# A change to a kernel

A Trainium2 kernel in raw Bass. Each change is traced through the code before it is run; then its result is given, and at the end why.

## The inputs

From the reference program:

~~~python
D_MODEL = 2048
BATCH = 1
SEQ = 256
DEPTH = 2
N_MIXERS = 2
FOX_HEADS = 16
FOX_HEAD_DIM = D_MODEL // FOX_HEADS
RET_HEADS = 8
RET_QK_DIM = D_MODEL // RET_HEADS
RET_V_DIM = 2 * RET_QK_DIM
D_FF = 4 * D_MODEL
Q_BLOCK = 128
RET_CHUNK = 128
RMS_EPS = 1e-6
ROPE_BASE = 10000.0
N_FOX = (DEPTH + 1) // 2
N_RET = DEPTH // 2
kernel_name = "fox_retnet_hybrid_trunk"
_drawn_inputs = setup_inputs
def setup_inputs(seed: int = 0) -> dict:
    key = jax.random.key(seed)
    ks = jax.random.split(key, 24)
    D = D_MODEL
    def w(k, shape, fan_in):
        return jax.random.normal(k, shape, jnp.float32) * (fan_in ** -0.5)
    def gain(k, shape):
        return 1.0 + 0.05 * jax.random.normal(k, shape, jnp.float32)
    fd = FOX_HEADS * FOX_HEAD_DIM
    rk = RET_HEADS * RET_QK_DIM
    rv = RET_HEADS * RET_V_DIM
    return {
        "x": jax.random.normal(ks[0], (BATCH, SEQ, D), jnp.float32),
        "fox_norm": gain(ks[1], (N_FOX, D)),
        "fox_wq": w(ks[2], (N_FOX, D, fd), D),
        "fox_wk": w(ks[3], (N_FOX, D, fd), D),
        "fox_wv": w(ks[4], (N_FOX, D, fd), D),
        "fox_wf": w(ks[5], (N_FOX, D, FOX_HEADS), D),
        "fox_bf": jax.random.uniform(ks[6], (N_FOX, FOX_HEADS), jnp.float32, 1.0, 5.0),
        "fox_wo": w(ks[7], (N_FOX, fd, D), fd),
        "ret_norm": gain(ks[8], (N_RET, D)),
        "ret_wq": w(ks[9], (N_RET, D, rk), D),
        "ret_wk": w(ks[10], (N_RET, D, rk), D),
        "ret_wv": w(ks[11], (N_RET, D, rv), D),
        "ret_wg": w(ks[12], (N_RET, D, rv), D),
        "ret_gn": gain(ks[13], (N_RET, rv)),
        "ret_wo": w(ks[14], (N_RET, rv, D), rv),
        "mlp_norm": gain(ks[15], (DEPTH, D)),
        "mlp_up": w(ks[16], (DEPTH, D, D_FF), D),
        "mlp_down": w(ks[17], (DEPTH, D_FF, D), D_FF),
        "final_norm": gain(ks[18], (D,)),
    }
def setup_inputs(seed=0):
    import zlib
    import numpy as np
    out = dict(_drawn_inputs(seed))
    spreads = {}
    factors = {'ret_gn': 3.155}
    for name, (base, spread) in spreads.items():
        noise = np.random.default_rng([zlib.crc32(name.encode()), seed]).standard_normal(out[name].shape)
        drawn = base * np.exp(spread * noise) if base else spread * noise
        out[name] = __import__('jax').numpy.asarray(drawn.astype(out[name].dtype))
    for name, factor in factors.items():
        out[name] = (out[name] * factor).astype(out[name].dtype)
    return out
~~~

## The kernel

This version passes the check below. Parts that the changes do not touch are left out, as marked.

~~~python
from contextlib import ExitStack
import concourse.bass as bass
from concourse import mybir
from concourse.alu_op_type import AluOpType as ALU
F32 = mybir.dt.float32
F32R = mybir.dt.float32r
ACT = mybir.ActivationFunctionType
AX_X = mybir.AxisListType.X
P = 128
D = 2048
S = 256
TOKS = S // P
NB = 512
KT = D // P
PER_SLOT = 2
SLOTS = KT // PER_SLOT
SW = PER_SLOT * NB
RAW = 4
QUADS = D // NB
FOX_HEADS, FOX_DIM = 16, 128
HPG = NB // FOX_DIM
GROUPS = FOX_HEADS // HPG
RET_HEADS, RET_QK, RET_V = 8, 256, 512
RET_HALF = RET_HEADS // 2
D_FF = 8192
SUPER = D_FF // D
EPS = 1e-6
MASKED = -3e38
# ... lines 29 to 34 stand in the diff
C_COS = C_MASK + 3 * P
# ... lines 36 to 40 left out
class Tally:
    def __init__(self, *names):
        self.base = dict.fromkeys(names, 0)
        self.off = dict.fromkeys(names, 0)
    def __call__(self, name, more=0):
        base, off = self.base[name], self.off[name] + more
        return off if isinstance(base, int) and base == 0 else base + off
    def up(self, name, by=1):
        self.off[name] += by
    def loop(self, eng, n, body, **per_round):
        before, start = dict(self.base), dict(self.off)
        with eng.Fori(0, n) as i:
            for k, d in per_round.items():
                self.base[k] = i * d + before[k]
            body(i)
        moved = {k: self.off[k] - start[k] for k in self.off if self.off[k] != start[k]}
        assert moved == per_round, (moved, per_round)
        for k, d in per_round.items():
            self.base[k] = before[k]
            self.off[k] = start[k] + n * d
def build_trunk(nc, x, w_stream, gain_t, gains, gn, wf, bf, consts, decay, out):
    with ExitStack() as ctx:
        def sb(name, cols, dt=F32, parts=P):
            return ctx.enter_context(nc.sbuf_tensor(name, [parts, cols], dt))
        def sem(name):
            return ctx.enter_context(nc.semaphore(name))
# ... lines 67 to 74 stand in the diff
        gain = sb("gain", D)
        gain_cols = sb("gain_cols", KT)
        stage = [sb(f"stage{t}", NB) for t in range(TOKS)]
        evac = [sb(f"evac{t}", NB) for t in range(TOKS)]
        wf_split = sb("wf_split", max(WF_COLS + P - 2 * FOX_HEADS, 6 * P), F32R)
# ... lines 80 to 88 left out
        at = [0]
# ... lines 90 to 95 left out
        inv_ms = cols(TOKS)
# ... lines 97 to 115 left out
        gate_rows = scratch[0:2 * FOX_HEADS, 4352:4352 + S]
# ... lines 117 to 123 stand in the diff
        decay_t = cut(3456, 384)
# ... lines 125 to 130 stand in the diff
        tr = [bank(f"tr{t}") for t in range(TOKS)]
        sc = [bank(f"sc{b}") for b in range(2)]
        mix = [bank(f"mix{b}") for b in range(2)]
        raw_in = [sem(f"raw_in{r}") for r in range(RAW)]
        hi_made = sem("hi_made")
        lo_made = sem("lo_made")
        w_used = sem("w_used")
        acc_done = pair("acc_done")
        acc_out = pair("acc_out")
        staged = pair("staged")
        tr_done = pair("tr_done")
        tr_hi = pair("tr_hi")
        tr_out = pair("tr_out")
# ... lines 144 to 151 left out
        squared = sem("squared")
# ... lines 153 to 165 left out
        inner_made = sem("inner_made")
        v_hi_made = pair("v_hi_made")
        mixed = sem("mixed")
        gsq, gmean_made, groot_made, grstd_made = (sem(n) for n in (
# ... lines 170 to 175 stand in the diff
            if not (isinstance(value, int) and value <= 0):
                eng.wait_ge(s, value)
# ... lines 178 to 218 left out
        def _(pool):
            pool.memset(wf_split[:, WF_COLS:].bitcast(F32), 0.0).then_inc(zeros_set, 1)
# ... lines 221 to 227 stand in the diff
                for t in range(TOKS):
                    wait(pool, staged[t], last_use[n])
                pool.dma_start(gain[:, :], gains[n]).then_inc(gain_in, 16)
            pool.wait_ge(lo_made, SLOTS)
# ... lines 232 to 239 stand in the diff
                pool.dma_start(decay_t, decay[bass.ds(T("head"), 1)].rearrange("o p n -> (o p) n")
                               ).then_inc(table_in, 16)
                pool.dma_start(gn_t, gn[bass.ds(T("head"), 1)].rearrange("o p n -> (o p) n")
# ... lines 243 to 287 stand in the diff
                wait(pe, tr_out[tok], T(f"tr{tok}"))
                for j in range(NB // P):
                    m = pe.transpose(tr[tok][:, j * P:(j + 1) * P], stage[tok][:, j * P:(j + 1) * P], ident)
                m.then_inc(tr_done[tok], 1)
                T.up(f"tr{tok}")
            def run_block(lhs, mid0=None, mid1=None, fresh=False):
# ... lines 294 to 306 stand in the diff
                pe.wait_ge(x0_in[n] if tok == 0 else x1_in, 16)
                wait(pe, tr_out[n % 2], T(f"tr{n % 2}"))
# ... lines 309 to 317 left out
            def forget_gate():
                pe.wait_ge(wf_made, 1)
                pe.wait_ge(zeros_set, 2)
# ... lines 321 to 330 stand in the diff
                rows = 2 * FOX_HEADS
# ... lines 332 to 359 left out
            def transpose_probs(j):
                b = mix[j % 2]
                pe.wait_ge(probs_made, T("group") * HPG + (j + 1))
                if j >= 2:
                    pe.wait_ge(pT_out, T("group") * HPG + (j - 1))
                for part in range(3):
# ... lines 366 to 372 stand in the diff
                    v_cols = slice(j * FOX_DIM, (j + 1) * FOX_DIM)
                    o = tr[tok][:, j * P:(j + 1) * P]
# ... lines 375 to 389 left out
            def v_block():
# ... lines 391 to 407 left out
                T.up("group")
# ... lines 409 to 415 stand in the diff
            batch_of_x(1, 0)
# ... lines 417 to 423 left out
            product(xT, 0, 4, 8, fresh="by quads")
            product(xT, 1, 4, 7, fresh="by quads")
# ... lines 426 to 432 stand in the diff
                turn_gate()
            def group_and_k(i):
                run_block(xT, k_pending, q_own_and_cum)
                v_block()
                run_block(xT, mix_pending, k_own)
# ... lines 438 to 468 stand in the diff
                    pe.wait_ge(tr_out[t], T(f"tr{t}"))
                q = [qkT[:, dd * S:(dd + 1) * S] for dd in range(2)]
# ... lines 471 to 476 left out
                T.up("ret_head")
# ... lines 478 to 484 stand in the diff
                    pe.matmul(mix[t][:, :], inner_hi[:, c], v_lo[v_t], start=False, stop=False)
# ... lines 486 to 492 left out
            def ret_head(i):
                ret_v_and_gate(i)
# ... lines 495 to 540 stand in the diff
                act.activation(evac[tok][:, :], h[:, bass.ds(quad * NB + tok * D, NB)], ACT.Square,
                               accum_out=sumsq[:, bass.ds(quad + tok * QUADS, 1)]).then_inc(squared, 1)
# ... lines 543 to 549 left out
            def x_hi(tok, n):
                T.up(f"tr{n % 2}")
# ... lines 552 to 559 stand in the diff
            x_hi(0, 1)
# ... lines 561 to 586 left out
            def proj(scale, dst):
                acc_to(0, stage[0][:, :], ACT.Copy, factor(0, scale))
                split(0, 2)
                batch_qk(0, dst)
# ... lines 591 to 597 stand in the diff
                b, p = 2 * (j % 2), probs[j % 2]
# ... lines 599 to 605 left out
            def q_and_v(g):
# ... lines 607 to 615 left out
                probs_T(2)
# ... lines 617 to 629 stand in the diff
            act.wait_ge(norm_made, 1)
            proj(rstd, kT)
            act.wait_ge(gate_zed, 1)
# ... lines 633 to 687 stand in the diff
                    act.wait_ge(norm_made, 4)
                    for n in range(QUADS // 2, QUADS):
                        c = y[:, D + n * NB:D + (n + 1) * NB]
                        act.activation(c, c, ACT.Copy, scale=rstd_tok[:, 1:2]).then_inc(scaled_act, 1)
# ... lines 692 to 697 left out
            def ret_head(i):
# ... lines 699 to 701 left out
# ... lines 702 to 718 stand in the diff
                act.wait_ge(gmean_made, T("ret_head", 1))
# ... lines 720 to 739 stand in the diff
                dve.wait_ge(dve_step, T("step"))
            def split(first, last, block0=False):
                for s in range(first, last):
                    dve.wait_ge(hi_made, s + 1 if block0 else T("block") * SLOTS + (SLOTS + s + 1))
# ... lines 744 to 754 stand in the diff
                                  gain[:, bass.ds(quad * NB, NB)], ALU.mult).then_inc(staged[tok], 1)
# ... lines 756 to 770 left out
            def x_lo(tok, n):
                T.up(f"hi{n % 2}")
# ... lines 773 to 781 stand in the diff
# ... lines 782 to 813 left out
            def normalised(j):
# ... lines 815 to 818 left out
                dve.tensor_scalar(p[:, P:3 * P], p[:, P:3 * P], row_inv[:, b + 1:b + 2], None,
                                  ALU.mult).then_inc(probs_made, 1)
            def k_part(middle=None):
                split(0, 5)
# ... lines 823 to 829 stand in the diff
            def log_sigmoid():
# ... lines 831 to 837 left out
                for t in range(TOKS):
                    f_cols = slice(t * FOX_HEADS, (t + 1) * FOX_HEADS)
# ... lines 840 to 845 left out
            def q_and_v(g):
# ... lines 847 to 858 left out
                dve.scalar_tensor_tensor(negc[low, 0:P], sc[0][low, P:2 * P], -1.0, negc[low, 0:P].bitcast(F32),
# ... lines 860 to 866 stand in the diff
# ... lines 867 to 870 left out
# ... lines 871 to 881 stand in the diff
            k_part(gate_rows_out)
            log_sigmoid()
# ... lines 884 to 893 stand in the diff
                else:
                    ins = dve.scalar_tensor_tensor(h_cols, acc[tok][:, :], scale[:, tok:tok + 1], h_cols,
                                                   ALU.mult, ALU.add)
                ins.then_inc(acc_out[tok], 1)
# ... lines 898 to 957 stand in the diff
# ... lines 958 to 965 left out
            def gated_out(tok):
                dve.wait_ge(gated[tok], T("ret_head", 1))
                dve.scalar_tensor_tensor(stage[tok][:, :], mix[tok][:, :], grstd[:, tok:tok + 1], gate_r[tok],
                                         ALU.mult, ALU.mult).then_inc(staged[tok], 1)
            def ret_head(i):
                rotated(0)
# ... lines 972 to 978 stand in the diff
                                             ALU.mult, ALU.subtract).then_inc(acc_out[tok], 1)
# ... lines 980 to 985 left out
                dve.tensor_tensor(inner_lo, inner, inner_hi.bitcast(F32), ALU.subtract).then_inc(inner_made, 1)
# ... lines 987 to 1008 stand in the diff
                c = slice(t * D + n * NB, t * D + (n + 1) * NB)
                return dve.tensor_tensor(y[:, c], h[:, c], gain[:, n * NB:(n + 1) * NB], ALU.mult)
# ... lines 1011 to 1023 stand in the diff
                dve.tensor_scalar(mean_eps_tok[:, col], mean_tok[:, col], 1.0 / D, EPS, ALU.mult,
                                  ALU.add).then_inc(mean_made, 1)
                dve.wait_ge(root_made, T("mixer_norm", 1 + t))
# ... lines 1027 to 1031 left out
def weight_stream(fox_wk, fox_wq, fox_wv, fox_wo, ret_wq, ret_wk, ret_wv, ret_wg, ret_wo, mlp_up, mlp_down):
    import numpy as np
    stream = np.empty((BLOCKS, SLOTS, P, PER_SLOT, NB), np.float32)
    count = 0
    def put(*parts):
        nonlocal count
        at = 0
        for w in parts:
            n = w.shape[1]
# ... lines 1041 to 1050 stand in the diff
        for w in (fox_wk, fox_wq, fox_wv):
# ... lines 1052 to 1117 left out
    ins = [nc.dram_tensor(f"in_{n}", v.shape, F32, kind="ExternalInput").ap() for n, v in arrays.items()]
# ... lines 1119 to 1122 left out
~~~

## The check

Each version is built for the chip and then run in the instruction-level simulator with its race detector on. The run must end, and the outputs must be finite and agree with the reference within bounds. A version can fail by a data race, a semaphore race, a deadlock, NaN or inf, wrong values, a read of memory that it has not written, or a refusal by the build. The simulator fills memory that was never written with NaN and refuses most reads of bytes that still belong to an earlier tile.

## Change 1, to the kernel above

~~~diff
--- before.py
+++ after.py
@@ -29,6 +29,8 @@
 FOX_BLOCKS = GROUPS * 3 + QUADS
 MLP_BLOCKS = SUPER * 2 * QUADS
 RET_BLOCKS = 2 * (RET_HALF * 3 + QUADS)
+UPS = NB // P
+MLP_ACC = SUPER * QUADS * 3
 WF_COLS = KT * 2 * FOX_HEADS
 BLOCKS = FOX_BLOCKS + RET_BLOCKS + 2 * MLP_BLOCKS
 C_ID, C_TRI, C_ONE, C_MASK = 0, P, 2 * P, 3 * P
@@ -67,8 +69,7 @@
         def pair(name):
             return [sem(f"{name}{t}") for t in range(TOKS)]
         h = sb("h", TOKS * D)
-        xT_hi, xT_lo = sb("xT_hi", TOKS * D, F32R), sb("xT_lo", TOKS * D, F32R)
-        aT_hi, aT_lo = sb("aT_hi", TOKS * D, F32R), sb("aT_lo", TOKS * D, F32R)
+        xT, aT = sb("xT", 2 * TOKS * D, F32R), sb("aT", 2 * TOKS * D, F32R)
         raw = sb("raw", RAW * SW)
         w_hi, w_lo = sb("w_hi", SLOTS * SW, F32R), sb("w_lo", SLOTS * SW, F32R)
         const = sb("const", C_END)
@@ -117,7 +118,8 @@
         log_f = sb("log_f", TOKS * FOX_HEADS)
         bias_f = cut(3840 + 32 * 6, FOX_HEADS)
         qkT = cut(0, 4 * S)
-        v_hi, v_lo = ([part[:, (t + 1) * D - NB:(t + 1) * D] for t in range(TOKS)] for part in (aT_hi, aT_lo))
+        v_hi, v_lo = ([aT[:, (KT - NB // P) * 2 * S + (c * TOKS + t) * NB:][:, 0:NB] for t in range(TOKS)]
+                      for c in range(2))
         gate_r = [cut(2048 + t * NB, NB) for t in range(TOKS)]
         inner = cut(3072, 384)
         inner_hi, inner_lo = wf_split[:, 0:3 * P], wf_split[:, 3 * P:6 * P]
@@ -125,6 +127,14 @@
         gn_t = cut(3840, RET_V)
         rot = cut(4352, 4 * S)
         y = raw
+        def piece(buf, kt, part, tok=None):
+            start = (2 * kt + part) * S
+            return buf[:, start:start + S] if tok is None else buf[:, start + tok * P:start + (tok + 1) * P]
+        def quad_of(buf, quad, part, tok):
+            view = buf[:, :].rearrange("p (k c s) -> p k c s", k=KT, c=2)
+            return view[:, bass.ds(quad * (NB // P), NB // P), part, tok * P:(tok + 1) * P]
+        def by_kt(tile):
+            return tile[:, :].rearrange("p (k s) -> p k s", k=NB // P)
         def bank(name):
             return ctx.enter_context(nc.psum_tensor(name, [P, NB], F32))
         acc = [bank(f"acc{t}") for t in range(TOKS)]
@@ -170,6 +180,7 @@
             "gsq", "gmean_made", "groot_made", "grstd_made"))
         gated = pair("gated")
         scaled_dve, scaled_act = sem("scaled_dve"), sem("scaled_act")
+        low_out, up_squared, up_hi, up_made = (sem(n) for n in ("low_out", "up_squared", "up_hi", "up_made"))
         stored = sem("stored")
         block = ctx.enter_context(nc.Block())
         def wait(eng, s, value):
@@ -221,7 +232,7 @@
             pool.memset(log_f_group[:, :], 0.0).then_inc(zeros_set, 1)
             pool.dma_start(bias_f, bf).then_inc(bias_in, 16)
             fox_staged = QUADS
-            mlp_staged = SUPER * QUADS + QUADS
+            mlp_staged = QUADS
             ret_staged = RET_HEADS * 2 + QUADS
             last_use = [0, fox_staged, fox_staged + mlp_staged, fox_staged + mlp_staged + ret_staged]
             def load_gain(n):
@@ -232,8 +243,8 @@
             load_gain(0)
             load_gain(1)
             load_gain(2)
-            T = Tally("head", "block")
-            T.up("block", FOX_BLOCKS + MLP_BLOCKS)
+            T = Tally("head", "acc")
+            T.up("acc", FOX_BLOCKS + MLP_ACC)
             def head(i):
                 wait(pool, inner_made, T("head"))
                 wait(pool, gated[1], T("head"))
@@ -243,45 +254,48 @@
                                ).then_inc(table_in, 16)
                 pool.wait_ge(table_in, T("head") * 32 + 32)
                 for t in range(TOKS):
-                    pool.wait_ge(acc_out[t], T("block") + 3)
+                    pool.wait_ge(acc_out[t], T("acc") + 3)
                     pool.tensor_tensor(gate_r[t], gate_r[t], gn_t, ALU.mult).then_inc(gated[t], 1)
                 T.up("head")
-                T.up("block", 3)
+                T.up("acc", 3)
             head(0)
-            T.loop(pool, RET_HALF - 1, head, head=1, block=3)
-            T.up("block", QUADS)
-            T.loop(pool, RET_HALF, head, head=1, block=3)
+            T.loop(pool, RET_HALF - 1, head, head=1, acc=3)
+            T.up("acc", QUADS)
+            T.loop(pool, RET_HALF, head, head=1, acc=3)
             load_gain(3)
         @block.tensor
         def _(pe):
-            T = Tally("block", "tr0", "tr1", "staged0", "staged1", "group", "ret_head")
+            T = Tally("block", "acc", "up", "tr0", "tr1", "staged0", "staged1", "group", "ret_head")
+            def next_block():
+                T.up("block")
+                T.up("acc")
             def product(lhs, tok, first, last, fresh=False):
-                hi_t, lo_t = lhs
                 for s in range(first, last):
                     if s == 0:
-                        wait(pe, acc_out[tok], T("block"))
+                        wait(pe, acc_out[tok], T("acc"))
                         if fresh is True:
                             pe.wait_ge(tr_out[tok], T(f"tr{tok}"))
                     if fresh == "by quads" and s * PER_SLOT % (NB // P) == 0:
                         n = s * PER_SLOT // (NB // P)
                         pe.wait_ge(tr_out[n % 2], (tok * QUADS + n) // 2 + 1)
+                    if fresh == "by ups" and tok == 0:
+                        pe.wait_ge(up_made, T("up") - KT + (s + 1) * PER_SLOT)
                     if tok == 0:
                         pe.wait_ge(lo_made, T("block") * SLOTS + (s + 1))
                     for kk in range(PER_SLOT):
                         kt = s * PER_SLOT + kk
-                        x_cols = slice(tok * D + kt * P, tok * D + (kt + 1) * P)
+                        hi, lo = piece(lhs, kt, 0, tok), piece(lhs, kt, 1, tok)
                         w_cols = slot_cols(s, kk)
-                        pe.matmul(acc[tok][:, :], hi_t[:, x_cols], w_hi[:, w_cols], start=(kt == 0), stop=False)
-                        pe.matmul(acc[tok][:, :], hi_t[:, x_cols], w_lo[:, w_cols], start=False, stop=False)
-                        m = pe.matmul(acc[tok][:, :], lo_t[:, x_cols], w_hi[:, w_cols], start=False,
-                                      stop=(kt == KT - 1))
+                        pe.matmul(acc[tok][:, :], hi, w_hi[:, w_cols], start=(kt == 0), stop=False)
+                        pe.matmul(acc[tok][:, :], hi, w_lo[:, w_cols], start=False, stop=False)
+                        m = pe.matmul(acc[tok][:, :], lo, w_hi[:, w_cols], start=False, stop=(kt == KT - 1))
                     if s == SLOTS - 1:
                         m.then_inc(acc_done[tok], 1)
                     elif tok == TOKS - 1:
                         m.then_inc(w_used, 1)
             def batch(tok, by_act=False, blocks_ago=0):
                 if by_act:
-                    pe.wait_ge(acc_out[tok], T("block", 1 - blocks_ago))
+                    pe.wait_ge(acc_out[tok], T("acc", 1 - blocks_ago))
                 else:
                     T.up(f"staged{tok}")
                     pe.wait_ge(staged[tok], T(f"staged{tok}"))
@@ -294,13 +308,38 @@
                 product(lhs, 0, 0, 5, fresh)
                 if mid0:
                     mid0()
-                product(lhs, 0, 5, 8)
+                product(lhs, 0, 5, 8, fresh if fresh == "by ups" else False)
                 product(lhs, 1, 0, 4, fresh)
                 if mid1:
                     mid1()
                 product(lhs, 1, 4, 8)
+                next_block()
+            def up_block(first=None):
+                for j in range(UPS):
+                    bank = acc[j % 2]
+                    for s in (2 * j, 2 * j + 1):
+                        if s == 2 * j:
+                            wait(pe, acc_out[j % 2], T("acc", j // 2))
+                        pe.wait_ge(lo_made, T("block") * SLOTS + (s + 1))
+                        if first and s == 1:
+                            first()
+                        for kk in range(KT // 2):
+                            kt = s % 2 * (KT // 2) + kk
+                            if first and s == 1 and kt == KT - NB // P:
+                                for t in range(TOKS):
+                                    pe.wait_ge(tr_out[t], T(f"tr{t}"))
+                            w_cols = slice(s * SW + kk * P, s * SW + (kk + 1) * P)
+                            both = xT[:, 2 * kt * S:2 * (kt + 1) * S]
+                            pe.matmul(bank[:, :], w_hi[:, w_cols], both, start=(kt == 0), stop=False)
+                            m = pe.matmul(bank[:, 0:S], w_lo[:, w_cols], piece(xT, kt, 0), start=False,
+                                          stop=(kt == KT - 1))
+                        if s % 2:
+                            m.then_inc(acc_done[j % 2], 1)
+                        else:
+                            m.then_inc(w_used, 1)
                 T.up("block")
-            xT, aT = (xT_hi, xT_lo), (aT_hi, aT_lo)
+                T.up("acc", 2)
+                T.up("up", UPS)
             pending = lambda: batch(1)
             own = lambda: batch(0)
             def batch_of_x(tok, n):
@@ -321,10 +360,9 @@
                 z = sc[1][:, 0:S]
                 for kt in range(KT):
                     f_cols = slice(kt * 2 * FOX_HEADS, kt * 2 * FOX_HEADS + P)
-                    for x_t in (xT_hi, xT_lo):
-                        x_both = x_t[:, :].rearrange("p (t d) -> p t d", t=TOKS)[:, :, kt * P:(kt + 1) * P]
-                        m = pe.matmul(z, wf_split[:, f_cols], x_both, start=(kt == 0 and x_t is xT_hi),
-                                      stop=(kt == KT - 1 and x_t is xT_lo))
+                    for part in range(2):
+                        m = pe.matmul(z, wf_split[:, f_cols], piece(xT, kt, part), start=(kt == 0 and part == 0),
+                                      stop=(kt == KT - 1 and part == 1))
                 m.then_inc(gate_done, 1)
             def turn_gate():
                 pe.wait_ge(gate_out, 1)
@@ -366,7 +404,7 @@
                     m = pe.transpose(b[:, part * P:(part + 1) * P], probs[j % 2][:, part * P:(part + 1) * P], ident)
                 m.then_inc(pT_done, 1)
             def mix_values(tok, blocks_ago):
-                pe.wait_ge(acc_out[tok], T("block", 1 - blocks_ago))
+                pe.wait_ge(acc_out[tok], T("acc", 1 - blocks_ago))
                 pe.wait_ge(pT_out, T("group") * HPG)
                 wait(pe, tr_out[tok], T(f"tr{tok}"))
                 for j in range(HPG):
@@ -409,7 +447,7 @@
                 product(xT, 1, 5, 7)
                 mix_values(0, 0)
                 product(xT, 1, 7, 8)
-                T.up("block")
+                next_block()
             def mix_pending():
                 mix_values(1, 1)
             product(xT, 0, 0, 3, fresh="by quads")
@@ -426,7 +464,7 @@
             forget_gate()
             k_own()
             product(xT, 1, 7, 8, fresh="by quads")
-            T.up("block")
+            next_block()
             pe.wait_ge(const_in, 16)
             def k_pending_and_gate():
                 k_pending()
@@ -438,31 +476,29 @@
             run_block(xT, k_pending_and_gate, q_own_and_cum)
             v_block()
             run_block(xT, mix_pending, k_own)
-            T.loop(pe, GROUPS - 2, group_and_k, block=3, tr0=3, tr1=3, group=1)
+            T.loop(pe, GROUPS - 2, group_and_k, block=3, acc=3, tr0=3, tr1=3, group=1)
             run_block(xT, k_pending, q_own_and_cum)
             v_block()
             run_block(aT, mix_pending, own, fresh=True)
             T.loop(pe, QUADS - 1, lambda i: run_block(aT, pending, own),
-                   block=1, tr0=1, tr1=1, staged0=1, staged1=1)
+                   block=1, acc=1, tr0=1, tr1=1, staged0=1, staged1=1)
             def mlp(last):
-                run_block(xT, pending, own, fresh=True)
-                def ups(i):
-                    T.loop(pe, QUADS - 1, lambda i: run_block(xT, pending, own),
-                           block=1, tr0=1, tr1=1, staged0=1, staged1=1)
+                up_block(first=pending)
+                def ups(n):
+                    T.loop(pe, n, lambda i: up_block(), block=1, acc=2, up=UPS)
                 def chunk(i):
-                    ups(i)
-                    run_block(aT, pending, fresh=True)
-                    T.loop(pe, QUADS - 1, lambda i: run_block(aT), block=1)
-                    run_block(xT, None, own)
-                T.loop(pe, SUPER - 1, chunk, block=2 * QUADS, tr0=QUADS, tr1=QUADS, staged0=QUADS, staged1=QUADS)
-                ups(None)
+                    run_block(aT, fresh="by ups")
+                    T.loop(pe, QUADS - 1, lambda i: run_block(aT), block=1, acc=1)
+                    ups(QUADS)
+                ups(QUADS - 1)
+                T.loop(pe, SUPER - 1, chunk, block=2 * QUADS, acc=3 * QUADS, up=KT)
                 if last:
-                    run_block(aT, pending, fresh=True)
-                    T.loop(pe, QUADS - 1, lambda i: run_block(aT), block=1)
+                    run_block(aT, fresh="by ups")
+                    T.loop(pe, QUADS - 1, lambda i: run_block(aT), block=1, acc=1)
                 else:
-                    run_block(aT, pending, own, fresh=True)
+                    run_block(aT, None, own, fresh="by ups")
                     T.loop(pe, QUADS - 1, lambda i: run_block(aT, pending, own),
-                           block=1, tr0=1, tr1=1, staged0=1, staged1=1)
+                           block=1, acc=1, tr0=1, tr1=1, staged0=1, staged1=1)
             mlp(last=False)
             def ret_scores():
                 for t in range(TOKS):
@@ -478,7 +514,7 @@
             def ret_mix():
                 pe.wait_ge(inner_made, T("ret_head"))
                 for t in range(TOKS):
-                    pe.wait_ge(acc_out[t], T("block"))
+                    pe.wait_ge(acc_out[t], T("acc"))
                 def mix_one(t, part, v_t, first, last):
                     c = slice(part * P, (part + 1) * P)
                     pe.matmul(mix[t][:, :], inner_hi[:, c], v_hi[v_t], start=first, stop=False)
@@ -495,46 +531,53 @@
                 run_block(xT, pending, own)
             def ret_half(first_pending, last):
                 run_block(xT, first_pending, own, fresh=(first_pending is pending))
-                T.loop(pe, RET_HALF - 1, ret_head, block=3, tr0=2, tr1=2, staged0=2, staged1=2, ret_head=1)
+                T.loop(pe, RET_HALF - 1, ret_head, block=3, acc=3, tr0=2, tr1=2, staged0=2, staged1=2, ret_head=1)
                 ret_v_and_gate(None)
                 if last:
                     run_block(aT, pending, own, fresh=True)
                     T.loop(pe, QUADS - 1, lambda i: run_block(aT, pending, own),
-                           block=1, tr0=1, tr1=1, staged0=1, staged1=1)
+                           block=1, acc=1, tr0=1, tr1=1, staged0=1, staged1=1)
                 else:
                     run_block(aT, pending, fresh=True)
-                    T.loop(pe, QUADS - 1, lambda i: run_block(aT), block=1)
+                    T.loop(pe, QUADS - 1, lambda i: run_block(aT), block=1, acc=1)
             ret_half(pending, last=False)
             ret_half(None, last=True)
             mlp(last=True)
         @block.scalar
         def _(act):
-            T = Tally("block", "tr0", "tr1", "squared", "group", "ret_head", "norm")
-            def split(first, last, block0=False):
+            T = Tally("block", "acc", "used", "up", "tr0", "tr1", "squared", "group", "ret_head", "norm")
+            def next_block():
+                T.up("block")
+                T.up("acc")
+                T.up("used", SLOTS - 1)
+            def split(first, last, block0=False, ups=False):
                 for s in range(first, last):
                     use = s // RAW + 1
                     if block0:
                         act.wait_ge(raw_in[s % RAW], 16 * use)
                     else:
                         act.wait_ge(raw_in[s % RAW], T("block") * (16 * SLOTS // RAW) + 16 * (SLOTS // RAW + use))
-                        if s == SLOTS - 1:
-                            act.wait_ge(acc_done[1], T("block", 1))
+                        if ups and s % 2:
+                            act.wait_ge(acc_done[s // 2 % 2], T("acc", s // 4 + 1))
+                        elif ups:
+                            act.wait_ge(w_used, T("used", s // 2 + 1))
+                        elif s == SLOTS - 1:
+                            act.wait_ge(acc_done[1], T("acc", 1))
                         else:
-                            act.wait_ge(w_used, T("block") * (SLOTS - 1) + (s + 1))
+                            act.wait_ge(w_used, T("used", s + 1))
                     act.activation(w_hi[:, s * SW:(s + 1) * SW], raw[:, s % RAW * SW:(s % RAW + 1) * SW],
                                    ACT.Copy).then_inc(hi_made, 1)
             def batch_hi(tok, dst, quad):
                 T.up(f"tr{tok}")
                 act.wait_ge(tr_done[tok], T(f"tr{tok}"))
-                act.activation(dst[:, bass.ds(quad * NB + tok * D, NB)], tr[tok][:, :],
-                               ACT.Copy).then_inc(tr_hi[tok], 1)
+                act.activation(quad_of(dst, quad, 0, tok), by_kt(tr[tok]), ACT.Copy).then_inc(tr_hi[tok], 1)
             def batch_qk(tok, dst):
                 act.wait_ge(tr_done[tok], T(f"tr{tok}", 1))
                 act.activation(dst.rearrange("p (j s) -> p j s", j=4)[:, :, tok * P:(tok + 1) * P],
                                tr[tok][:, :].rearrange("p (j s) -> p j s", j=4), ACT.Copy).then_inc(tr_out[tok], 1)
                 T.up(f"tr{tok}")
             def acc_to(tok, dst, func, scale):
-                act.wait_ge(acc_done[tok], T("block", 1))
+                act.wait_ge(acc_done[tok], T("acc", 1))
                 act.activation(dst, acc[tok][:, :], func, scale=scale).then_inc(acc_out[tok], 1)
             def square(tok, quad):
                 wait(act, squared, T("squared"))
@@ -552,8 +595,7 @@
                 act.wait_ge(tr_done[n % 2], T(f"tr{n % 2}"))
                 for j in range(NB // P):
                     kt = n * (NB // P) + j
-                    c = slice(tok * D + kt * P, tok * D + (kt + 1) * P)
-                    ins = act.activation(xT_hi[:, c], tr[n % 2][:, j * P:(j + 1) * P], ACT.Copy,
+                    ins = act.activation(piece(xT, kt, 0, tok), tr[n % 2][:, j * P:(j + 1) * P], ACT.Copy,
                                          scale=gain_cols[:, kt:kt + 1])
                 ins.then_inc(tr_hi[n % 2], 1)
             x_hi(0, 0)
@@ -591,7 +633,7 @@
                 split(2, 6)
                 acc_to(1, stage[1][:, :], ACT.Copy, factor(1, scale))
                 split(6, 8)
-                T.up("block")
+                next_block()
                 batch_qk(1, dst)
             def exponentials(j):
                 act.wait_ge(score_out, T("group") * HPG + (j + 1))
@@ -617,13 +659,13 @@
                 split(1, 3)
                 probs_T(3)
                 split(3, 4)
-                batch_hi(0, aT_hi, g)
+                batch_hi(0, aT, g)
                 split(4, 7)
                 acc_to(1, v_fox[1], ACT.Copy, factor(1, rstd))
                 split(7, 8)
-                T.up("block")
+                next_block()
                 T.up("group")
-                batch_hi(1, aT_hi, g)
+                batch_hi(1, aT, g)
             def group_and_k(g):
                 q_and_v(g)
                 proj(rstd, kT)
@@ -633,55 +675,62 @@
             act.activation(gate_e, gate_a, ACT.Exp, scale=-1.0).then_inc(gate_exp, 1)
             act.wait_ge(gate_exp, 1)
             act.activation(gate_l, gate_e, ACT.Ln, bias=1.0).then_inc(gate_ln, 1)
-            T.loop(act, GROUPS - 1, group_and_k, block=3, tr0=3, tr1=3, group=1)
+            T.loop(act, GROUPS - 1, group_and_k, block=3, acc=3, used=3 * (SLOTS - 1), tr0=3, tr1=3, group=1)
             q_and_v(GROUPS - 1)
             def add_block(n, normed=False, batches=False, feeds=True):
                 if normed:
-                    act.wait_ge(acc_out[0], T("block", 1))
+                    act.wait_ge(acc_out[0], T("acc", 1))
                     square(0, n)
                 if feeds:
                     split(0, 2)
                 if batches:
-                    batch_hi(0, xT_hi, n)
+                    batch_hi(0, xT, n)
                 if feeds:
                     split(2, 7)
                 if normed:
-                    act.wait_ge(acc_out[1], T("block", 1))
+                    act.wait_ge(acc_out[1], T("acc", 1))
                     square(1, n)
                 if feeds:
                     split(7, 8)
-                T.up("block")
+                next_block()
                 if batches:
-                    batch_hi(1, xT_hi, n)
+                    batch_hi(1, xT, n)
             def adds(normed):
                 if normed:
                     T.loop(act, QUADS, lambda n: add_block(n, normed=True, batches=True),
-                           block=1, tr0=1, tr1=1, squared=2)
+                           block=1, acc=1, used=SLOTS - 1, tr0=1, tr1=1, squared=2)
                 else:
-                    T.loop(act, QUADS, add_block, block=1)
+                    T.loop(act, QUADS, add_block, block=1, acc=1, used=SLOTS - 1)
             def up_block(u):
-                acc_to(0, evac[0][:, :], ACT.Relu, 1.0)
-                split(0, 2)
-                batch_hi(0, aT_hi, u)
-                split(2, 7)
-                acc_to(1, evac[1][:, :], ACT.Relu, 1.0)
-                split(7, 8)
+                for j in range(UPS):
+                    b = j % 2
+                    split(2 * j, 2 * j + 1, ups=True)
+                    act.wait_ge(acc_done[b], T("acc", j // 2 + 1))
+                    act.activation(evac[b][:, 0:S], acc[b][:, S:2 * S], ACT.Copy).then_inc(low_out, 1)
+                    split(2 * j + 1, 2 * j + 2, ups=True)
+                    act.wait_ge(up_squared, T("up", j + 1))
+                    act.activation(aT[:, bass.ds((u * UPS + j) * 2 * S, S)], stage[b][:, S:2 * S],
+                                   ACT.Copy).then_inc(up_hi, 1)
                 T.up("block")
-                batch_hi(1, aT_hi, u)
+                T.up("acc", 2)
+                T.up("used", UPS)
+                T.up("up", UPS)
             def mlp(last):
                 def ups():
-                    T.loop(act, QUADS, up_block, block=1, tr0=1, tr1=1)
+                    T.loop(act, QUADS, up_block, block=1, acc=2, used=UPS, up=UPS)
                 def chunk(i):
                     ups()
                     adds(normed=False)
                 act.wait_ge(squared, T("squared"))
                 T.up("norm")
-                T.loop(act, SUPER - 1, chunk, block=2 * QUADS, tr0=QUADS, tr1=QUADS)
+                T.loop(act, SUPER - 1, chunk, block=2 * QUADS, acc=3 * QUADS,
+                       used=QUADS * (UPS + SLOTS - 1), up=KT)
                 ups()
                 if last:
-                    T.loop(act, QUADS - 1, lambda n: add_block(n, normed=True), block=1, squared=2)
+                    T.loop(act, QUADS - 1, lambda n: add_block(n, normed=True),
+                           block=1, acc=1, used=SLOTS - 1, squared=2)
                     for t in range(TOKS):
-                        act.wait_ge(acc_out[t], T("block", 1))
+                        act.wait_ge(acc_out[t], T("acc", 1))
                         square(t, QUADS - 1)
                         act.wait_ge(mean_made, T("norm", 1 + t))
                         act.activation(root_tok[:, t:t + 1], mean_eps_tok[:, t:t + 1], ACT.Sqrt).then_inc(root_made, 1)
@@ -702,17 +751,17 @@
                 split(2, 7)
                 acc_to(1, evac[1][:, :], ACT.Copy, factor(1, rstd))
                 split(7, 8)
-                T.up("block")
+                next_block()
                 batch_qk(1, qkT)
                 def high_v(tok):
-                    act.wait_ge(acc_done[tok], T("block", 1))
+                    act.wait_ge(acc_done[tok], T("acc", 1))
                     act.activation(v_hi[tok], acc[tok][:, :], ACT.Copy,
                                    scale=factor(tok, rstd)).then_inc(v_hi_made[tok], 1)
                 high_v(0)
                 split(0, 7)
                 high_v(1)
                 split(7, 8)
-                T.up("block")
+                next_block()
                 act.wait_ge(mixed, T("ret_head", 1))
                 for t in range(TOKS):
                     act.activation(gate_r[t], mix[t][:, :], ACT.Square, accum_out=gsum[:, t:t + 1]).then_inc(gsq, 1)
@@ -720,20 +769,23 @@
                 act.activation(groot, gmean, ACT.Sqrt).then_inc(groot_made, 1)
                 acc_to(0, gate_r[0], ACT.Silu, factor(0, rstd))
                 split(0, 2)
-                batch_hi(0, aT_hi, i)
+                batch_hi(0, aT, i)
                 split(2, 7)
                 acc_to(1, gate_r[1], ACT.Silu, factor(1, rstd))
                 split(7, 8)
-                T.up("block")
-                batch_hi(1, aT_hi, i)
+                next_block()
+                batch_hi(1, aT, i)
                 T.up("ret_head")
             for half in range(2):
-                T.loop(act, RET_HALF, ret_head, block=3, tr0=2, tr1=2, ret_head=1)
+                T.loop(act, RET_HALF, ret_head, block=3, acc=3, used=3 * (SLOTS - 1), tr0=2, tr1=2, ret_head=1)
                 adds(normed=(half == 1))
             mlp(last=True)
         @block.vector
         def _(dve):
-            T = Tally("block", "hi0", "hi1", "step", "norm", "mixer_norm", "group", "ret_head")
+            T = Tally("block", "acc", "up", "hi0", "hi1", "step", "norm", "mixer_norm", "group", "ret_head")
+            def next_block():
+                T.up("block")
+                T.up("acc")
             def step(ins):
                 ins.then_inc(dve_step, 1)
                 T.up("step")
@@ -744,11 +796,10 @@
                     c = slice(s * SW, (s + 1) * SW)
                     dve.tensor_tensor(w_lo[:, c], raw[:, s % RAW * SW:(s % RAW + 1) * SW],
                                       w_hi[:, c].bitcast(F32), ALU.subtract).then_inc(lo_made, 1)
-            def batch_lo(tok, dst_hi, dst_lo, quad):
+            def batch_lo(tok, dst, quad):
                 T.up(f"hi{tok}")
                 dve.wait_ge(tr_hi[tok], T(f"hi{tok}"))
-                c = bass.ds(quad * NB + tok * D, NB)
-                dve.tensor_tensor(dst_lo[:, c], tr[tok][:, :], dst_hi[:, c].bitcast(F32),
+                dve.tensor_tensor(quad_of(dst, quad, 1, tok), by_kt(tr[tok]), quad_of(dst, quad, 0, tok).bitcast(F32),
                                   ALU.subtract).then_inc(tr_out[tok], 1)
             def gained(tok, quad):
                 dve.tensor_tensor(stage[tok][:, :], h[:, bass.ds(quad * NB + tok * D, NB)],
@@ -773,9 +824,8 @@
                 dve.wait_ge(tr_hi[n % 2], T(f"hi{n % 2}"))
                 for j in range(NB // P):
                     kt = n * (NB // P) + j
-                    c = slice(tok * D + kt * P, tok * D + (kt + 1) * P)
-                    ins = dve.scalar_tensor_tensor(xT_lo[:, c], tr[n % 2][:, j * P:(j + 1) * P],
-                                                   gain_cols[:, kt:kt + 1], xT_hi[:, c].bitcast(F32),
+                    ins = dve.scalar_tensor_tensor(piece(xT, kt, 1, tok), tr[n % 2][:, j * P:(j + 1) * P],
+                                                   gain_cols[:, kt:kt + 1], piece(xT, kt, 0, tok).bitcast(F32),
                                                    ALU.mult, ALU.subtract)
                 ins.then_inc(tr_out[n % 2], 1)
             x_lo(0, 0)
@@ -823,7 +873,7 @@
                 if middle:
                     middle()
                 split(5, 8)
-                T.up("block")
+                next_block()
             def gate_rows_out():
                 dve.wait_ge(gate_done, 1)
                 dve.tensor_copy(gate_rows, sc[1][0:2 * FOX_HEADS, 0:S]).then_inc(gate_out, 1)
@@ -860,7 +910,7 @@
                                          ALU.mult, ALU.subtract).then_inc(cum_out, 1)
                 dve.wait_ge(cum_out, T("group", 1))
                 split(4, 8)
-                T.up("block")
+                next_block()
                 masked(0)
                 normalised(0)
                 masked(1)
@@ -871,11 +921,11 @@
                 split(0, 1)
                 normalised(3)
                 split(1, 4)
-                batch_lo(0, aT_hi, aT_lo, g)
+                batch_lo(0, aT, g)
                 split(4, 8)
-                T.up("block")
+                next_block()
                 T.up("group")
-                batch_lo(1, aT_hi, aT_lo, g)
+                batch_lo(1, aT, g)
             def group_and_k(g):
                 q_and_v(g)
                 k_part()
@@ -884,10 +934,10 @@
             dve.wait_ge(const_in, 16)
             dve.wait_ge(zeros_set, 2)
             dve.tensor_copy(pick, const[0:C_ROWS, C_PICK:C_PICK + HPG])
-            T.loop(dve, GROUPS - 1, group_and_k, block=3, hi0=1, hi1=1, step=2 * HPG + 1, group=1)
+            T.loop(dve, GROUPS - 1, group_and_k, block=3, acc=3, hi0=1, hi1=1, step=2 * HPG + 1, group=1)
             q_and_v(GROUPS - 1)
             def add(tok, n, scale):
-                dve.wait_ge(acc_done[tok], T("block", 1))
+                dve.wait_ge(acc_done[tok], T("acc", 1))
                 h_cols = h[:, bass.ds(n * NB + tok * D, NB)]
                 if scale is None:
                     ins = dve.tensor_tensor(h_cols, acc[tok][:, :], h_cols, ALU.add)
@@ -898,60 +948,64 @@
             def add_block(n, scale, batches=False, feeds=True):
                 add(0, n, scale)
                 if batches:
-                    dve.wait_ge(acc_out[0], T("block", 1))
+                    dve.wait_ge(acc_out[0], T("acc", 1))
                     gained(0, n)
                 if feeds:
                     split(0, 2)
                 if batches:
-                    batch_lo(0, xT_hi, xT_lo, n)
+                    batch_lo(0, xT, n)
                 if feeds:
                     split(2, 7)
                 add(1, n, scale)
                 if batches:
-                    dve.wait_ge(acc_out[1], T("block", 1))
+                    dve.wait_ge(acc_out[1], T("acc", 1))
                     gained(1, n)
                 if feeds:
                     split(7, 8)
-                T.up("block")
+                next_block()
                 if batches:
-                    batch_lo(1, xT_hi, xT_lo, n)
+                    batch_lo(1, xT, n)
             def adds(scale, batches):
                 if batches:
                     dve.wait_ge(gain_in, T("norm") * 16)
-                    T.loop(dve, QUADS, lambda n: add_block(n, scale, True), block=1, hi0=1, hi1=1)
+                    T.loop(dve, QUADS, lambda n: add_block(n, scale, True), block=1, acc=1, hi0=1, hi1=1)
                 else:
-                    T.loop(dve, QUADS, lambda n: add_block(n, scale), block=1)
+                    T.loop(dve, QUADS, lambda n: add_block(n, scale), block=1, acc=1)
             def up_block(u):
-                def squares(tok):
-                    dve.wait_ge(acc_out[tok], T("block", 1))
-                    dve.tensor_tensor(stage[tok][:, :], evac[tok][:, :], evac[tok][:, :],
-                                      ALU.mult).then_inc(staged[tok], 1)
-                squares(0)
-                split(0, 2)
-                batch_lo(0, aT_hi, aT_lo, u)
-                split(2, 7)
-                squares(1)
-                split(7, 8)
+                for j in range(UPS):
+                    b = j % 2
+                    total, sq = stage[b][:, 0:S], stage[b][:, S:2 * S]
+                    split(2 * j, 2 * j + 1)
+                    dve.wait_ge(low_out, T("up", j + 1))
+                    dve.tensor_tensor(total, acc[b][:, 0:S], evac[b][:, 0:S], ALU.add).then_inc(acc_out[b], 1)
+                    dve.wait_ge(acc_out[b], T("acc", j // 2 + 1))
+                    dve.scalar_tensor_tensor(sq, total, 0.0, total, ALU.max, ALU.mult).then_inc(up_squared, 1)
+                    split(2 * j + 1, 2 * j + 2)
+                    dve.wait_ge(up_hi, T("up", j + 1))
+                    at = (u * UPS + j) * 2 * S
+                    dve.tensor_tensor(aT[:, bass.ds(at + S, S)], sq, aT[:, bass.ds(at, S)].bitcast(F32),
+                                      ALU.subtract).then_inc(up_made, 1)
                 T.up("block")
-                batch_lo(1, aT_hi, aT_lo, u)
+                T.up("acc", 2)
+                T.up("up", UPS)
             def mlp(last):
                 norm_for_mlp()
                 def ups():
-                    T.loop(dve, QUADS, up_block, block=1, hi0=1, hi1=1)
+                    T.loop(dve, QUADS, up_block, block=1, acc=2, up=UPS)
                 def chunk(i):
                     ups()
                     adds(inv_ms, False)
-                T.loop(dve, SUPER - 1, chunk, block=2 * QUADS, hi0=QUADS, hi1=QUADS)
+                T.loop(dve, SUPER - 1, chunk, block=2 * QUADS, acc=3 * QUADS, up=KT)
                 ups()
                 if last:
-                    T.loop(dve, QUADS - 1, lambda n: add_block(n, inv_ms), block=1)
+                    T.loop(dve, QUADS - 1, lambda n: add_block(n, inv_ms), block=1, acc=1)
                 else:
                     adds(inv_ms, True)
             adds(None, True)
             mlp(last=False)
             norm_for_mixer()
             def rotated(tok):
-                dve.wait_ge(acc_out[tok], T("block", 1))
+                dve.wait_ge(acc_out[tok], T("acc", 1))
                 e = evac[tok][:, :].rearrange("p (m f d) -> p m f d", m=2, f=2)
                 o = stage[tok][:, :].rearrange("p (m f d) -> p m f d", m=2, f=2)
                 r = [rot[:, k * S:(k + 1) * S].rearrange("p (m d) -> p m d", m=2) for k in range(4)]
@@ -972,7 +1026,7 @@
                 split(0, 7)
                 rotated(1)
                 split(7, 8)
-                T.up("block")
+                next_block()
                 def low_v(tok):
                     dve.wait_ge(v_hi_made[tok], T("ret_head", 1))
                     dve.scalar_tensor_tensor(v_lo[tok], acc[tok][:, :], rstd[:, tok:tok + 1], v_hi[tok].bitcast(F32),
@@ -987,22 +1041,22 @@
                 split(4, 7)
                 low_v(1)
                 split(7, 8)
-                T.up("block")
+                next_block()
                 dve.wait_ge(gsq, T("ret_head") * TOKS + TOKS)
                 dve.tensor_scalar(gmean, gsum, 1.0 / RET_V, EPS, ALU.mult, ALU.add).then_inc(gmean_made, 1)
                 dve.wait_ge(groot_made, T("ret_head", 1))
                 step(dve.reciprocal(grstd, groot))
                 gated_out(0)
                 split(0, 2)
-                batch_lo(0, aT_hi, aT_lo, i)
+                batch_lo(0, aT, i)
                 split(2, 7)
                 gated_out(1)
                 split(7, 8)
-                T.up("block")
-                batch_lo(1, aT_hi, aT_lo, i)
+                next_block()
+                batch_lo(1, aT, i)
                 T.up("ret_head")
             for half in range(2):
-                T.loop(dve, RET_HALF, ret_head, block=3, hi0=1, hi1=1, step=5, ret_head=1)
+                T.loop(dve, RET_HALF, ret_head, block=3, acc=3, hi0=1, hi1=1, step=5, ret_head=1)
                 adds(None, half == 1)
             mlp(last=True)
             def final_gain(t, n):
@@ -1011,13 +1065,13 @@
             dve.wait_ge(gain_in, 16 * 4)
             dve.wait_ge(lo_made, BLOCKS * SLOTS)
             for t in range(TOKS):
-                dve.wait_ge(acc_out[t], T("block"))
+                dve.wait_ge(acc_out[t], T("acc"))
                 for n in range(QUADS - 1):
                     final_gain(t, n)
             for t in range(TOKS):
                 col = slice(t, t + 1)
                 add(t, QUADS - 1, inv_ms)
-                dve.wait_ge(acc_out[t], T("block", 1))
+                dve.wait_ge(acc_out[t], T("acc", 1))
                 step(final_gain(t, QUADS - 1))
                 dve.wait_ge(squared, T("norm") * TOKS * QUADS + TOKS * (QUADS - 1) + 1 + t)
                 step(dve.tensor_reduce(mean_tok[:, col], sumsq[:, t * QUADS:(t + 1) * QUADS], AX_X, ALU.add))
@@ -1041,10 +1095,14 @@
             stream[count, :, :, :, at:at + n] = w.reshape(SLOTS, PER_SLOT, P, n).transpose(0, 2, 1, 3)
             at += n
         count += 1
+    def put_up(w):
+        nonlocal count
+        stream[count].reshape(UPS, 2, P, KT // 2, P)[...] = w.reshape(2, KT // 2, P, UPS, P).transpose(3, 0, 2, 1, 4)
+        count += 1
     def mlp(up, down):
         for c in range(SUPER):
             for u in range(QUADS):
-                put(up[:, c * D + u * NB:c * D + (u + 1) * NB])
+                put_up(up[:, c * D + u * NB:c * D + (u + 1) * NB])
             for n in range(QUADS):
                 put(down[c * D:(c + 1) * D, n * NB:(n + 1) * NB])
     for g in range(GROUPS):
~~~

### Trace

1. Hunks in order.
- Constants: `UPS = 4`, `MLP_ACC = 4*4*3 = 48`.
- Four tensors become `xT` and `aT`, each 2·2·2048 = 8192 F32R columns. The total size is unchanged.
- `v_hi`, `v_lo` move inside `aT`. `piece`, `quad_of`, `by_kt` are new.
- Semaphores `low_out`, `up_squared`, `up_hi`, `up_made` are added.
- Pool: `mlp_staged` shrinks, and `acc` replaces `block`.
- PE: `product` uses `piece`; `up_block` is new; the forget gate and `mlp` are reworked.
- Scalar: `split(ups=)`, `used`, a new `up_block`.
- Vector: `batch_lo`, `up_block`, `acc`.
- Host: `put_up`.

2. Layout. A kt piece sits at `(2*kt + part)*S`; the last one ends at 31·256 + 256 = 8192, in bounds. `quad_of` views k=16, c=2, s=256 and takes 4 pieces by 128 tokens. `by_kt` gives [128, 4, 128] from `tr`. The shapes agree, each VectorE call has one PSUM input, and the same-size bitcast keeps them. The forget gate's `piece(xT, kt, part)` is 256 contiguous columns against `z` of 256, tokens in the old order.

3. Weights. `put_up` reshapes 2048×512 to (half, kt%8, row, j, col) and transposes to (j, half, row, kt%8, col). Slot s = 2j+half then holds eight 128-column tiles. PE reads `s*SW + kk*P` with `kt = s % 2 * 8 + kk`: s=0 gives kt 0..7, s=1 gives 8..15, s=7 gives j=3, kt 8..15. The order matches. The slice is contiguous, so the reshaped assignment lands in `stream`.

4. Arithmetic. `both` is hi then lo, 512 columns. The bank gets w_hi·x_hi in 0:S and w_hi·x_lo in S:2S; w_lo·x_hi adds into 0:S. Does the second matmul spoil the lo half? Only kt=0 of the first matmul has `start`, which clears the whole bank's bits and covers all 512 columns. Later matmuls accumulate where bits are set, as the Trainium skill's PSUM page states. The lo half never gets a `stop` of its own, but the same page says `last_mm` has no observable effect on hardware. `max(total,0)*total` is relu squared. The same three products are summed, and tile `u*4+j` matches the row order of `down`.

5. Counts. An up block increments `acc_done[0]`, `[1]`, `[0]`, `[1]`: two per bank, matching `T.up("acc", 2)`. `w_used` rises at even slots, four times, matching `used=UPS`. A chunk makes 4·2+4 = 12 `acc`, 4·4+4·7 = 44 `used`, 16 `up`, 8 `block`, as the loops declare. PE blocks per MLP: 1+3+3·(4+4)+4 = 32 = `MLP_BLOCKS`. Pool starts at 16+48 = 64 `acc`, which is fox 16 plus four chunks of 12. Staged in the first MLP is now 4, only from the `batches=True` adds.

6. Weight slot reuse. ScalarE overwrites slot s for the next block. For s=1 it waits `acc_done[0] >= acc+1`; for s=5 `acc_done[0] >= acc+2`; for s=7 `acc_done[1] >= acc+2`. Each is the end of that tile's group. For s=4 it waits `used+3`, the third even slot. VectorE follows through `hi_made`. All eight are covered.

7. First up block: is `xT` complete? At s=0, kt 0..7 read quads 0 and 1. The preceding add blocks ran `batch(1)` for quad 2, whose `wait(pe, tr_out[tok], ...)` covered quad 1. At s=1 `first()` transposes quad 3 of tok 1 and first waits for quad 2; `batch(0)` for quad 3 had done so for tok 0. At kt=12 the loop waits both `tr_out` at the raised count. Every quad is waited for before its read.

8. Up-tile handshake, bank b. PE at j=2 waits `acc_out[0] >= acc+1`. ScalarE waits `acc_done[b]` and copies S:2S to `evac[b]`; VectorE waits `low_out >= up+j+1` and only then reads bank b. So the two readers never share the bank in time, and PE returns only after `acc_out[b]`. Is `evac[b]` overwritten while the previous total reads it? ScalarE's `acc_done[b]` for j+2 follows PE's wait on `acc_out[b]`, which that add raised.

9. `stage[b]`. VectorE waits on its own `acc_out[b]` before reading `total`. ScalarE waits `up_squared >= up+j+1` before reading `sq`; VectorE waits `up_hi` before using `aT` hi, and before any later rewrite of `sq`. VectorE's own low subtraction reads `sq` two tiles before the rewrite; between them VectorE waits on its own `acc_out[b]`, raised by an add that it issues after that subtraction. At entry, PE's transposes of `stage` precede VectorE's `batch_lo` of quad 3.

10. Down block. PE waits `up_made >= up-16+2(s+1)`: in the first chunk up=16, so s=0 needs 2, s=3 needs 8, s=7 needs 16. Those are kt pairs 0..1, 6..7, 14..15. The second segment passes `"by ups"` too, so s=5..7 are not skipped. Tok 1 comes later on PE. Second chunk: up=32, s=0 needs 18. Correct. Rewriting `aT` in the next chunk follows `acc_done` of an up tile, after all down matmuls.

11. Cycle? ScalarE order is split(2j), low copy, split(2j+1), wait `up_squared`. VectorE order is lo of 2j, total, square, lo of 2j+1, wait `up_hi`. In an up block after the first, PE needs only weights split one block earlier and `acc_out` from two tiles earlier. The last `up_made` comes after lo slot 7, which waits for PE's finished up block. Nothing waits backwards.

12. `v_hi`/`v_lo` now span kt 12..15: offsets 6144, 6656 and 7168, 7680. Head 3's `batch_hi(0, aT, 3)` therefore touches all four tiles instead of one. Before it ScalarE passes `act.wait_ge(mixed, ...)`, after which it reads both `mix` banks. The increment of `mixed` is left out, but that one wait already precedes reads of both. VectorE follows via `tr_hi`. Heads 0..2 use kt 0..11, disjoint.

13. After the MLP. `gained` rewrites `stage` after VectorE waited `up_hi`; `square` rewrites `evac[tok]` after `acc_out[tok]`. Names: `bank` and `at` are local in the new functions, and PE's old local tuples `xT, aT` are gone, so the closure supplies the tensors. Left-out ret lines may count `block`; the loop assertions constrain them, and the shown helpers use `acc`.

14. Weighing. No fault was found in counts, layouts, bank sharing or order. The riskiest new access is PE's read of freshly squared `aT` in the down block, closed by `pe.wait_ge(up_made, T("up") - KT + (s + 1) * PER_SLOT)`. What remains is builder behaviour with dynamic slices on the 4-D view, and unseen lines. The forecast is a pass.

Verdict before the run: it passes the check (chance of passing: 85 in 100).

### Result

The version passed the check. It also gave the right result on a Trainium2 chip.

## Why change 1 passed

A near version failed with a data race:

~~~text
RaceCondition: Single-core race (core 0)
READ(aT) without proper synchronization with prior op WRITE(aT) which is Activation instruction #356, but this READ is only synchronized with Activation instructions through #355.
Prior Instruction I-6835 : ACT Activation out=[dt.float32r@aT_set:R[Activation_tmp_6833][[8192, 128], [1, 256]]] in=[dt.float32@stage1_set+256:[[512, 128], [1, 256]], 0, 1, 0] func=ActivationFunctionType.Copy  update:S[up_hi]++1
[cut]
~~~

From that version to this one:

~~~diff
--- before.py
+++ after.py
@@ -279,5 +279,5 @@
                         n = s * PER_SLOT // (NB // P)
                         pe.wait_ge(tr_out[n % 2], (tok * QUADS + n) // 2 + 1)
-                    if fresh == "by ups":
+                    if fresh == "by ups" and tok == 0:
                         pe.wait_ge(up_made, T("up") - KT + (s + 1) * PER_SLOT)
                     if tok == 0:
@@ -309,5 +309,5 @@
                 if mid0:
                     mid0()
-                product(lhs, 0, 5, 8)
+                product(lhs, 0, 5, 8, fresh if fresh == "by ups" else False)
                 product(lhs, 1, 0, 4, fresh)
                 if mid1:
~~~

The easiest break is the first down block after the ups, where PE reads `aT` pieces that VectorE and ScalarE have just written. `pe.wait_ge(up_made, T("up") - KT + (s + 1) * PER_SLOT)` orders those reads: with `up` at 16, s=7 needs 16, so kt 14 and 15 are complete. The wait acts only in the tok-0 segments that receive `fresh`, so the one that reads kt 15 must receive it. `product(lhs, 0, 5, 8, fresh if fresh == "by ups" else False)` supplies it for s=5 to 7.

The near version called `product(lhs, 0, 5, 8)`, so its last tok-0 `up_made` wait was at s=4, for 10. `lo_made` still ordered much: VectorE issues `split(2 * j + 1, 2 * j + 2)` for slot 7 after the low piece of kt 14 but before that of kt 15. ScalarE likewise splits slot 7 just before its copy into kt 15. The message fits: the write comes from `stage1`, an odd tile, signals `up_hi`, and PE is ordered through #355 but not #356. #356 is likely that kt 15 copy; its output address is dynamic, so the message does not name the piece.

The deciding rule, from message and code, is that a cross-engine read needs a wait that follows the write. Tok 1 comes later on PE, so tok 0's waits cover it.

The trace in hindsight. The forecast was right, and by the right cause. Step 10 decided it: it ran the `up_made` wait for s=0, 3 and 7 and noted that the second segment passes `"by ups"`, which is exactly the line the near version lacked. Recounted, 8192 columns, 48, 64, 44 and 32 all hold. Step 12 rested on the left-out increment of `mixed`, and step 13 on left-out ret lines that might count `block`; the pass settles both for the simulator, and the right result on the chip agrees. The doubt in step 14 about dynamic slices on the 4-D view is settled by the build and run.

To carry over. When a producer's handshake moves to a finer counter and the consumer runs in several segments, check that every first-reading segment passes the flag that enables the wait, and follow the last piece, which other waits such as `lo_made` may not cover.
